# A change to a kernel

A Trainium2 kernel in raw Bass. Each change is traced through the code before it is run; then its result is given, and at the end why.

## The inputs

From the reference program:

~~~python
D_MODEL = 1024
BATCH = 1
SEQ = 256
DEPTH = 1
DEC_BATCH = 8
DEC_SEQ = 1
PAST_LEN = 2048
PAGE_SIZE = 128
C_CONF = D_MODEL
CONF_GROUPS = 16
K_CONF = 31
D_INNER = D_MODEL
SSM_HEAD_DIM = 64
N_SSM_HEADS = D_INNER // SSM_HEAD_DIM
N_SSM_GROUPS = 4
D_STATE = 128
K_SSM = 4
CHUNK = 128
CONV_DIM = D_INNER + 2 * N_SSM_GROUPS * D_STATE
D_MIX = C_CONF + D_INNER
IN_COLS = 2 * C_CONF + D_INNER + CONV_DIM + N_SSM_HEADS
N_EXPERT_GROUPS = 4
EXPERTS_PER_GROUP = 4
N_EXPERTS = N_EXPERT_GROUPS * EXPERTS_PER_GROUP
TOP_K = 2
D_FF_EXPERT = D_MODEL // 2
PLE_DIM = 256
EPS = 1e-6
kernel_name = 'hybrid_conv_ssd_hmoe_step'
~~~

The reference program's inputs, by name, type and shape:

~~~text
x_prompt: float32 [1, 256, 1024]
x_sample: float32 [8, 1, 1024]
p_prompt: float32 [1, 1, 256, 256]
p_sample: float32 [1, 8, 1, 256]
state_conf_conv: float32 [1, 8, 30, 1024]
state_ssm_conv: float32 [1, 8, 3, 2048]
state_ssm: float32 [1, 8, 16, 64, 128]
g_mix: float32 [1, 1024]
w_in: float32 [1, 1024, 5136]
conf_dw_w: float32 [1, 31, 1024]
conf_dw_b: float32 [1, 1024]
conf_ln_g: float32 [1, 1024]
conf_ln_b: float32 [1, 1024]
ssm_conv_w: float32 [1, 4, 2048]
ssm_conv_b: float32 [1, 2048]
dt_bias: float32 [1, 16]
a_log: float32 [1, 16]
d_skip: float32 [1, 16]
ssm_norm_g: float32 [1, 1024]
w_out: float32 [1, 2048, 1024]
g_ffn: float32 [1, 1024]
w_rg: float32 [1, 1024, 4]
b_rg: float32 [1, 4]
w_re: float32 [1, 1024, 16]
b_re: float32 [1, 16]
w_gate_e: float32 [1, 16, 1024, 512]
w_up_e: float32 [1, 16, 1024, 512]
w_down_e: float32 [1, 16, 512, 1024]
g_ple: float32 [1, 1024]
w_ple_gate: float32 [1, 1024, 1024]
w_ple: float32 [1, 256, 1024]
g_final: float32 [1024]
~~~

## The kernel

This version passes the check below. Parts that the changes do not touch are left out, as marked.

~~~python
from contextlib import ExitStack
import numpy as np
import concourse.bass as bass
from concourse import mybir
ALU = mybir.AluOpType
ACT = mybir.ActivationFunctionType
AX = mybir.AxisListType
F32 = mybir.dt.float32
I32 = mybir.dt.int32
P = 128
D = 1024
KD = D // P
NPR = 256
NSM = 8
T = NPR + NSM
KC = 31
KS = 4
NH = 16
HD = 64
NG = 4
NX = 16
Q = 128
NE = 16
CAP = 64
MAXQ = -(-T // CAP)
PAIRS = NE // 2
FF = 512
EPS = 1e-6
SLOT = 2048
MIXR = 4
MOER = 12
# ... lines 32 to 41 stand in the diff
_at = 0
for _n, _w in (("g_mix", 8), ("conv_b", 8), ("ln_g", 8), ("ln_b", 8), ("ssm_g", 8), ("g_ffn", 8), ("g_ple", 8),
# ... lines 44 to 46 left out
NPRM = _at
def build(nc, xT, pT, w_in, w_dt, w_out, w_moe, w_router, b_router, w_pleg, w_ple, params, hparams,
          conf_s, ssm_s, state_s, yT, conf_p_out, ssm_p_out, h_p_out, conf_s_out, ssm_s_out, h_s_out):
    with ExitStack() as ctx:
        def sb(name, shape, dt=F32):
            return ctx.enter_context(nc.sbuf_tensor(name, shape, dt))
        def sem(name):
            return ctx.enter_context(nc.semaphore(name))
        ring = sb("ring", [P, MOER, SLOT])
        h = sb("h", [P, KD, T])
        u = sb("u", [P, KD, T])
        prm = sb("prm", [P, NPRM])
        ident = sb("ident", [P, P])
        mean_k = sb("mean_k", [P, P])
# ... lines 61 to 66 stand in the diff
        xraw_s = sb("xraw_s", [P, NX, KS, NSM])
        xbc = sb("xbc", [P, NX, T])
        btok = sb("btok", [P, 2, NG, P])
        hst = sb("hst", [P, D])
        cbm = sb("cbm", [P, 2, NG, P])
        mexp = sb("mexp", [P, 2, 4, P])
# ... lines 73 to 79 stand in the diff
        htok = sb("htok", [P, 6, NH])
        chd = sb("chd", [P, KD, 16])
        dtx = sb("dtx", [P, KD, NSM])
        wdt = sb("wdt", [P, KD, NH])
        scratch = ring[:, MIXR:MOER, :].rearrange("p a b -> p (a b)")
# ... lines 85 to 90 stand in the diff
        xdt = x0[:, 0:2 * D].rearrange("p (c n) -> p c n", c=2)
        xdec = x0[:, 2 * D:4 * D].rearrange("p (c n) -> p c n", c=2)
        a0 = xbc[:, :, :].rearrange("p a b -> p (a b)")
# ... lines 94 to 105 left out
        before = c0[:, 896:1024]
# ... lines 107 to 117 left out
        tot = r0[:, 510:526]
# ... lines 119 to 128 stand in the diff
        SC = [7, 2]
# ... lines 130 to 137 stand in the diff
        stat_ready = sem("stat_ready")
        rs_ready = sem("rs_ready")
        u_ready = sem("u_ready")
        proj_ready = sem("proj_ready")
        proj_evac = sem("proj_evac")
        glu_ready = sem("glu_ready")
# ... lines 144 to 147 left out
        conv_done = sem("conv_done")
        conv_s_done = sem("conv_s_done")
        xconv_done = sem("xconv_done")
        xbc_ready = sem("xbc_ready")
        ln_mean = sem("ln_mean")
        ln_xc = sem("ln_xc")
        ln_sq = sem("ln_sq")
        ln_var = sem("ln_var")
        ln_rs = sem("ln_rs")
        ln_n = sem("ln_n")
        a_out_ready = sem("a_out_ready")
# ... lines 159 to 170 left out
        dif_ready = sem("dif_ready")
        exp_ready = sem("exp_ready")
        ea_ready = sem("ea_ready")
# ... lines 174 to 177 left out
        y_ready = sem("y_ready")
        hp_done = sem("hp_done")
# ... lines 180 to 186 left out
        y_s_ready = sem("y_s_ready")
        ycat_ready = sem("ycat_ready")
        gsq_ready = sem("gsq_ready")
# ... lines 190 to 195 stand in the diff
            ("conf_p", "ssm_p", "h_p", "conf_s", "ssm_s", "h_s", "y")]
        log_psum = sem("log_psum")
        utok_psum = sem("utok_psum")
        utok_ready = sem("utok_ready")
        r_dve = sem("r_dve")
        r_act = sem("r_act")
        assigned = sem("assigned")
        pos_psum = sem("pos_psum")
# ... lines 204 to 217 left out
        ytok_ready = sem("ytok_ready")
# ... lines 219 to 227 stand in the diff
        h_ple = sem("h_ple")
        yo_ready = sem("yo_ready")
        block = ctx.enter_context(nc.Block())
        @block.sync
        def _(sp):
# ... lines 233 to 240 stand in the diff
                src = w_in[n] if n < NWIN else w_out[n - NWIN]
                sp.dma_start(ring[:, n % MIXR, :], src).then_inc(mix_loaded[n % MIXR], 16)
            last_user = {n % MIXR: n for n in range(NWIN + NWOUT)}
            for j in range(MOER):
                s = MOE_SLOT[j]
# ... lines 246 to 252 stand in the diff
                    sp.wait_ge(snew_ready, KD)
                else:
                    sp.wait_ge(out_h_s, 16 * KD)
                    sp.wait_ge(y_s_ready, KD)
                sp.dma_start(ring[:, s, :], w_moe[0, j]).then_inc(moe_loaded[j], 16)
# ... lines 258 to 261 left out
            sp.wait_ge(routes, 1)
            end = sp.value_load(nsteps[0:1, 0:1], min_val=PAIRS, max_val=PAIRS * MAXQ)
            with sp.If(end > PAIRS):
                with sp.Fori(PAIRS, end, PAIRS) as first:
                    with sp.Fori(0, PAIRS) as pair:
# ... lines 267 to 276 stand in the diff
        def _(pool):
# ... lines 278 to 290 left out
            pool.dma_start(glu_s[:, :, 0:KC - 1, :], conf_s).then_inc(in_cs, 16)
            pool.dma_start(xraw_s[:, :, 0:KS - 1, :], ssm_s).then_inc(in_ss, 16)
            pool.dma_start(state, state_s).then_inc(in_st, 16)
            def new_states(i):
                pool.wait_ge(outer_ready, i + 1)
# ... lines 296 to 308 stand in the diff
                    pool.dma_start(ssm_s_out, xraw_s[:, :, 1:, :]).then_inc(out_ssm_s, 16)
# ... lines 310 to 312 left out
            pool.wait_ge(glu_ready, KD)
            pool.dma_start(conf_p_out, glu[:, :, NPR:]).then_inc(out_conf_p, 16)
            pool.dma_start(conf_s_out, glu_s[:, :, 1:, :]).then_inc(out_conf_s, 16)
            for i in range(2, KD):
# ... lines 317 to 326 stand in the diff
            g.iota(iota_s, [[1, P]], base=0, channel_multiplier=0, allow_small_or_imprecise_dtypes=True)
            g.iota(iota4, [[1, 4]], base=0, channel_multiplier=0, allow_small_or_imprecise_dtypes=True)\
                .then_inc(pool_self, 1)
# ... lines 330 to 338 stand in the diff
            n_self = [0]
            def link(ins):
# ... lines 341 to 359 stand in the diff
            act.wait_ge(dt_act, 1)
            a.activation(hs[:, 1, :], hs[:, 0, :], ACT.Abs).then_inc(dt_act, 1)
            act.wait_ge(dt_act, 2)
            a.activation(hs[:, 1, :], hs[:, 1, :], ACT.Exp, scale=-1.0).then_inc(dt_act, 1)
            a.activation(hp[:, 1:2], hp[:, 1:2], ACT.Exp).then_inc(dt_act, 1)
            def evacuate(s):
                kind, i = W_IN_ORDER[s]
                if kind == "g" and i >= 2:
                    act.wait_ge(glu_ready, i - 1)
                for q in range(2):
                    n = 2 * s + q
                    bank = n % 4 if s < NEARLY else n % 2
                    act.wait_ge(proj_ready, n + 1)
                    if kind == "g":
                        ins = a.activation(asg[:, q, i % 2, :], ps[:, bank, 0:T], ACT.Sigmoid if q else ACT.Copy)
                    elif kind == "x":
                        a.activation(xraw[:, 2 * i + q, KS - 1:], ps[:, bank, 0:NPR], ACT.Copy)
                        ins = a.activation(xraw_s[:, 2 * i + q, KS - 1, :], ps[:, bank, NPR:T], ACT.Copy)
# ... lines 378 to 386 stand in the diff
                        a.activation(hs[:, 4, c * Q:(c + 1) * Q], hs[:, 3, c * Q:(c + 1) * Q], ACT.Exp, scale=-1.0,
                                     bias=hs[:, 3, (c + 1) * Q - 1:(c + 1) * Q])
                    a.activation(hs[:, 4, NPR:T], hs[:, 5, NPR:T], ACT.Exp).then_inc(dt_act, 1)
            def exp_of(i):
                act.wait_ge(dif_ready, i + 1)
# ... lines 392 to 397 left out
            def decode(i):
# ... lines 399 to 406 left out
                for b in range(NSM):
                    ins = a.activation(outer[:, i % 2, b, :], ps[:, 2 + b // 4, (b % 4) * P:(b % 4 + 1) * P], ACT.Copy,
                                       scale=dtx[:, i, b:b + 1])
                ins.then_inc(outer_ready, 1)
            def keep_c(gr):
                act.wait_ge(cbc_psum, gr + 1)
                if gr >= 2:
                    act.wait_ge(y_s_ready, 2 * gr - 2)
# ... lines 415 to 421 stand in the diff
            act.wait_ge(xconv_done, NX // 2 + 1)
            a.activation(xbc[:, :, NPR:T], xbc[:, :, NPR:T], ACT.Silu).then_inc(xbc_ready, 1)
# ... lines 424 to 428 left out
            for i in range(2 * NG):
# ... lines 430 to 436 left out
                else:
# ... lines 438 to 458 stand in the diff
            a.activation(e2, t1, ACT.Exp).then_inc(r_act, 1)
            for t in range(2):
# ... lines 461 to 471 stand in the diff
                act.wait_ge(xg_psum, step + 1)
                a.activation(xg.rearrange("p (b c) n -> p b (c n)", b=2), ps[:, 5:7, :], ACT.Copy).then_inc(xg_ready, 1)
                act.wait_ge(hidt_psum, step)
                a.activation(hidt, ps[:, 2, :].rearrange("p (k n) -> p k n", k=4), ACT.Copy).then_inc(hidt_ready, 1)
# ... lines 476 to 493 stand in the diff
            tr = nc.tensor.transpose
            def mean_of(x, bank, w, n0=0, n=KD):
# ... lines 496 to 504 stand in the diff
                ins = mm(ps[0:NH, 7, 0:T], wdt[:, k, :], u[:, k, :], start=(k == 0), stop=(k == KD - 1))
            ins.then_inc(dt_ready, 1)
            def project(s):
                pe.wait_ge(mix_loaded[s % MIXR], 16 * (s // MIXR + 1))
                wv = ring[:, s % MIXR, :].rearrange("p (k n) -> p k n", k=KD)
# ... lines 510 to 516 stand in the diff
                    ins.then_inc(proj_ready, 1)
            def spread(i):
                c, gr = divmod(i, NG)
# ... lines 520 to 549 left out
            def spread_rows(m, gr, out_sem):
                if m == 12:
                    pe.wait_ge(outer_ready, 2 * gr + 2)
                elif gr:
                    pe.wait_ge(cbc_ready, gr)
# ... lines 555 to 557 left out
                for b in range(NSM):
# ... lines 559 to 565 stand in the diff
                for c in range(2):
# ... lines 567 to 597 left out
            for i in range(2 * NG):
# ... lines 599 to 603 left out
                else:
# ... lines 605 to 636 stand in the diff
                for k in range(KD):
                    ins = mm(ps[0:tn, 7, 20 * t:20 * t + 20], u[:, k, t0:t0 + tn], wr[:, k, :],
# ... lines 639 to 656 left out
            def gather():
                for c in range(KD):
                    for t, (_, tn) in enumerate(TOK):
# ... lines 660 to 665 stand in the diff
            pe.wait_ge(routes, 1)
            end = pe.value_load(nsteps[0:1, 1:2], min_val=PAIRS + 1, max_val=PAIRS * MAXQ + 1)
# ... lines 668 to 673 stand in the diff
                        for k in range(4):
                            for e in range(2):
# ... lines 676 to 678 left out
                                wv = ring[:, MOE_SLOT[j], :].rearrange("p (k n) -> p k n", k=4)
# ... lines 680 to 711 left out
# ... lines 712 to 738 stand in the diff
            n_self = [0]
            def link(ins):
                n_self[0] += 1
                ins.then_inc(dve_self, 1)
                dve.wait_ge(dve_self, n_self[0])
            def mark(ins):
# ... lines 745 to 757 stand in the diff
# ... lines 758 to 791 left out
            def decode_conv(j):
                dve.wait_ge(glu_ready, j + 1)
                pr = prod[:, 0:KC * NSM].rearrange("p (k b) -> p k b", k=KC)
                link(v.tensor_tensor(pr, glu_s[:, j], cw[:, j * KC:(j + 1) * KC].unsqueeze(2).to_broadcast([P, KC, NSM]),
                                     ALU.mult))
                link(v.tensor_reduce(cat[:, j, NPR:T], pr.rearrange("p k b -> p b k"), AX.X, ALU.add))
                v.tensor_scalar(cat[:, j, NPR:T], cat[:, j, NPR:T], par("conv_b", j), None, ALU.add)\
                    .then_inc(conv_s_done, 1)
# ... lines 800 to 818 left out
            def conv(j, k0, k1):
# ... lines 820 to 830 stand in the diff
                    if k < 2:
                        ins = v.tensor_scalar(acc, src, w, None if q else par("conv_b", j), ALU.mult,
                                              *(() if q else (ALU.add,)))
                    else:
                        dve.wait_ge(dve_self, at_tap[q])
                        ins = v.scalar_tensor_tensor(out=acc, in0=src, scalar=w, in1=acc, op0=ALU.mult, op1=ALU.add)
                    at_tap[q] = mark(ins)
# ... lines 838 to 851 stand in the diff
            v.tensor_tensor(hs[:, E, 0:NPR], hs[:, DT, 0:NPR], hs[:, DEC, 0:NPR], ALU.mult).then_inc(hrow_ready, 1)
# ... lines 853 to 908 left out
            def decode(i):
# ... lines 910 to 919 left out
                v.scalar_tensor_tensor(out=cat[:, 8 + i, NPR:T], in0=xbc[:, i, NPR:T], scalar=par("d_skip", i),
                                       in1=cat[:, 8 + i, NPR:T], op0=ALU.mult, op1=ALU.add).then_inc(y_s_ready, 1)
            dve.wait_ge(xbc_ready, NX // 2 + 1)
# ... lines 923 to 964 stand in the diff
# ... lines 965 to 1021 left out
            link(v.tensor_scalar(nr, mc, float(CAP), None, ALU.is_gt))
# ... lines 1023 to 1028 stand in the diff
                    ins = v.tensor_scalar(sel[:, t, :], iota_s, gs1[:, t, :], None, ALU.is_equal)
# ... lines 1030 to 1035 left out
            dve.wait_ge(m_out_ready, KD)
            link(make_sel())
            add_sel().then_inc(sel_ready, 1)
            dve.wait_ge(utok_psum, 3)
            v.tensor_copy(utok[0:NSM, 2, :].rearrange("p (b n) -> p b n", b=2), ps[0:NSM, 4:6, :])\
                .then_inc(utok_ready, 1)
            dve.sem_inc(sc_added[0], 1)
            dve.sem_inc(sc_added[1], 1)
            dve.sem_inc(selt_ready, 1)
            dve.wait_ge(routes, 1)
            end = dve.value_load(nsteps[0:1, 1:2], min_val=PAIRS + 1, max_val=PAIRS * MAXQ + 1)
            steps = dve.value_load(nsteps[0:1, 0:1], min_val=PAIRS, max_val=PAIRS * MAXQ)
            with dve.Fori(1, end) as step:
# ... lines 1049 to 1066 left out
                for c in range(KD):
                    dve.wait_ge(sc_psum[c % 2], 4 * step - 3 + c // 2)
                    v.tensor_tensor(h[:, c, :], h[:, c, :], ps[:, SC[c % 2], 0:T], ALU.add).then_inc(sc_added[c % 2], 1)
            dve.wait_ge(sc_added[0], 4 * steps + 1)
            dve.wait_ge(sc_added[1], 4 * steps + 1)
# ... lines 1072 to 1080 stand in the diff
    f = lambda a: np.asarray(a)
# ... lines 1082 to 1084 left out
    def slots(w, k, n):
        w = f(w)
        return w.reshape(k, P, w.shape[1] // n, n).transpose(2, 1, 0, 3).reshape(-1, P, k * n)
# ... lines 1088 to 1095 left out
    prm = [col(x["g_mix"], 8), col(x["conf_dw_b"], 8), col(x["conf_ln_g"], 8), col(x["conf_ln_b"], 8),
           col(x["ssm_norm_g"], 8), col(x["g_ffn"], 8), col(x["g_ple"], 8), col(x["g_final"], 8),
           col(np.repeat(f(x["d_skip"])[0], HD), 8), col(x["ssm_conv_b"], 16),
           feat(f(x["conf_dw_w"])[0], 8).reshape(P, -1), feat(f(x["ssm_conv_w"])[0], 16).reshape(P, -1)]
    rows = lambda a, b: np.concatenate([f(a).reshape(NPR, -1), f(b).reshape(NSM, -1)], axis=0)
    ar = {
        "xT": feat(rows(x["x_prompt"], x["x_sample"]), KD),
# ... lines 1103 to 1114 stand in the diff
        "ssm_s": feat(f(x["state_ssm_conv"])[0].transpose(1, 0, 2), NX),
# ... lines 1116 to 1144 left out
~~~

## The check

Each version is built for the chip and then run in the instruction-level simulator with its race detector on. The run must end, and the outputs must be finite and agree with the reference within bounds. A version can fail by a data race, a semaphore race, a deadlock, NaN or inf, wrong values, a read of memory that it has not written, or a refusal by the build. The simulator fills memory that was never written with NaN and refuses most reads of bytes that still belong to an earlier tile. The race detector takes semaphore waits and drains, with what follows from them, as order. Queue order serves between TensorE's matmuls and transposes, except in the row-tile case below; on another engine it does not order a compute instruction's write after an earlier compute instruction's read, whatever the distance. It also counts as data races, when nothing orders them, two engines on one PSUM bank and 32-partition quadrant, reads included; two matmuls from different row tiles of one tiling mode into one bank and quadrant; and two Pool instructions in which different Q7 cores both read or both write the same 16 partitions, the cores being counted from each operand's start partition. A wait on an engine's compute instruction covers its earlier compute instructions. Most reads of SBUF or PSUM bytes last written under another tensor's name are refused, padding included.

## Change 1, to the kernel above

~~~diff
--- before.py
+++ after.py
@@ -32,10 +32,11 @@
 NWIN = 20
 NWOUT = 8
 MOE_SLOT = [8, 4, 5, 6, 7, 9, 10, 11, 0, 1, 2, 3]
-W_IN_ORDER = [(kind, i) for g in range(4) for kind, i in (("g", g), ("x", 2 * g), ("x", 2 * g + 1))] + \
-             [("g", g) for g in range(4, 8)] + [("z", i) for i in range(4)]
-NEARLY = 12
+W_IN_ORDER = [(c[0], int(c[1])) for c in "g0 x0 x1 g1 x2 x3 g2 g3 x4 x5 g4 x6 x7 g5 g6 g7 z0 z1 z2 z3".split()]
+NEARLY = 13
 SLOT_AFTER = {0: 14, 2: 15, 4: 16, 5: 17, 6: 18, 7: 19}
+POOL_CONV = 2
+NORM_BANK = [None, 4, 0, 4, 4]
 AT = {ki: n for n, ki in enumerate(W_IN_ORDER)}
 TOK = [(0, 128), (128, 128), (256, 8)]
 PRM = {}
@@ -61,6 +62,7 @@
         mean_g = sb("mean_g", [P, P])
         causal = sb("causal", [P, P])[:, :]
         eps = sb("eps", [P, 1])
+        warm = sb("warm", [P, 12])
         glu = sb("glu", [P, KD, KC - 1 + NPR])
         cat = sb("cat", [P, 2 * KD, T])
         xraw = sb("xraw", [P, NX, KS - 1 + NPR])
@@ -73,7 +75,6 @@
         ea = sb("ea", [P, 4, P])
         prod = sb("prod", [P, 256])
         asg = sb("asg", [P, 2, 2, T])
-        lnv = asg[:, :, :, :].rearrange("p a b n -> p (a b) n")
         cdec = sb("cdec", [P, 4])
         hp = sb("hp", [NH, 2])
         hs = sb("hs", [NH, 6, T])
@@ -85,6 +86,8 @@
         state = scratch[:, 0:8192].rearrange("p (j b n) -> p j b n", j=KD, b=NSM)
         outer = scratch[:, 8192:10240].rearrange("p (q b n) -> p q b n", q=2, b=NSM)
         glu_s = scratch[:, 10240:12224].rearrange("p (j k b) -> p j k b", j=KD, k=KC)
+        part = outer[:, :, :, :].rearrange("p q b n -> p q (b n)")
+        part_sum = scratch[:, 14336:14336 + 4 * NPR]
         zs = scratch[:, 12224:12224 + KD * T].rearrange("p (j n) -> p j n", j=KD)
         cbc = scratch[:, 14336:16384].rearrange("p (q b n) -> p q b n", q=2, b=NSM)
         x0 = xraw[:, :, :].rearrange("p a b -> p (a b)")
@@ -119,10 +122,13 @@
         mc = r0[:, 526:527]
         nr = r0[:, 527:528]
         iota4 = r0[:, 528:532]
-        nsteps = sb("nsteps", [P, 2], I32)
-        pt = cat[:, 8:10, :]
-        sg = cat[:, 10:12, :]
+        nsteps = sb("nsteps", [P, 3], I32)
+        pt = btok[:, :, :, :].rearrange("p c g n -> p (c g n)")[:, 0:2 * T].rearrange("p (k n) -> p k n", k=2)
+        w_ple_k = [hst[:, :], cbm[:, :, :, :].rearrange("p c g n -> p (c g n)")]
+        pw = cat[:, 8:16, :]
+        sg = a0[:, 0:4 * T].rearrange("p (q n) -> p q n", q=4)
         yo = cat[:, 0:8, :]
+        sq2 = x0[:, 0:KD * T].rearrange("p (j n) -> p j n", j=KD)
         ps = ctx.enter_context(nc.psum_tensor("ps", [P, 8, 512], F32))
         XT = [2, 3, 5, 6]
         BC = [4, 7]
@@ -130,8 +136,9 @@
         def par(name, i=0, n=None):
             a, w = PRM[name]
             return prm[:, a + i:a + i + (1 if n is None else n)]
-        in_x, in_prm, in_h, in_dt, in_cs, in_ss, in_st, in_wr, in_p = [sem("in_" + n) for n in
-            ("x", "prm", "hparams", "wdt", "conf_s", "ssm_s", "state", "router", "ple")]
+        in_x = [sem(f"in_x{i}") for i in range(2)]
+        in_prm, in_h, in_dt, in_cs, in_ss, in_st, in_wr, in_p = [sem("in_" + n) for n in
+            ("prm", "hparams", "wdt", "conf_s", "ssm_s", "state", "router", "ple")]
         consts = sem("consts")
         mix_loaded = [sem(f"mix_loaded{i}") for i in range(MIXR)]
         sq_ready = sem("sq_ready")
@@ -190,6 +197,7 @@
         gstat = sem("gstat")
         grs = sem("grs")
         m_out_ready = sem("m_out_ready")
+        out_used = sem("out_used")
         o_psum = sem("o_psum")
         o_added = sem("o_added")
         out_conf_p, out_ssm_p, out_h_p, out_conf_s, out_ssm_s, out_h_s, out_y = [sem("out_" + n) for n in
@@ -219,9 +227,16 @@
         sc_psum = [sem(f"sc_psum{q}") for q in range(2)]
         sc_added = [sem(f"sc_added{q}") for q in range(2)]
         selw_parts = sem("selw_parts")
+        part_ready = sem("part_ready")
+        part_used = sem("part_used")
+        pconv_done = sem("pconv_done")
+        g_root = sem("g_root")
+        ln_root = sem("ln_root")
+        pw_psum = sem("pw_psum")
+        pw_ready = sem("pw_ready")
         gs_moved = sem("gs_moved")
         sel_half = sem("sel_half")
-        ple_loaded = sem("ple_loaded")
+        ple_loaded = [sem(f"ple_loaded{i}") for i in range(4)]
         gate_psum = sem("gate_psum")
         gate_sig = sem("gate_sig")
         gate_mul = sem("gate_mul")
@@ -233,8 +248,12 @@
             def read(n):
                 if n < NWIN:
                     sp.wait_ge(proj_ready, 2 * n + 2)
+                elif n < NWIN + NWOUT // 2:
+                    sp.wait_ge(out_used, n - NWIN + 1)
                 else:
-                    sp.wait_ge(o_psum, n - NWIN + 1)
+                    sp.wait_ge(o_psum, 2 * (n - NWIN - NWOUT // 2) + 2)
+            for i in range(2):
+                sp.dma_start(h[:, 4 * i:4 * i + 4, :], xT[:, 4 * i:4 * i + 4, :]).then_inc(in_x[i], 16)
             for n in range(NWIN + NWOUT):
                 if n >= MIXR:
                     read(n - MIXR)
@@ -246,7 +265,7 @@
                 if s < MIXR:
                     read(last_user[s])
                 elif s >= 9:
-                    sp.wait_ge(ycat_ready, 1)
+                    sp.wait_ge(ycat_ready, NG)
                     sp.wait_ge(out_conf_s, 16)
                     sp.wait_ge(y_s_ready, KD)
                 elif s == 8:
@@ -267,10 +286,13 @@
                         for j in range(MOER):
                             sp.wait_ge(moe_used[j], first + pair)
                             sp.dma_start(ring[:, MOE_SLOT[j], :], w_moe[pair, j]).then_inc(moe_loaded[j], 16)
-            for i in range(5):
+            for i in range(4):
                 sp.wait_ge(moe_used[i], end)
-                sp.dma_start(ring[:, MOE_SLOT[i], :], w_pleg[i] if i < 4 else w_ple).then_inc(ple_loaded, 16)
-            sp.wait_ge(out_y, 16 * KD)
+                sp.dma_start(ring[:, MOE_SLOT[i], :], w_pleg[i]).then_inc(ple_loaded[i], 16)
+            for j in range(0, KD, 2):
+                sp.wait_ge(yo_ready, j + 2)
+                sp.dma_start(yT[:, j:j + 2], yo[:, j:j + 2]).then_inc(out_y, 16)
+            sp.wait_ge(out_y, 16 * KD // 2)
             for s, n in ((out_conf_p, 1), (out_ssm_p, 1), (out_h_p, 1), (out_conf_s, 1), (out_ssm_s, 1), (out_h_s, KD)):
                 sp.wait_ge(s, 16 * n)
         @block.gpsimd
@@ -296,13 +318,30 @@
                 g.tensor_tensor(state[:, i], state[:, i], outer[:, i % 2], ALU.add).then_inc(snew_ready, 1)
                 pool.wait_ge(snew_ready, i + 1)
                 pool.dma_start(h_s_out[:, i], state[:, i]).then_inc(out_h_s, 16)
+            def add_part(q):
+                n = min(4, KC - 4 * q) * NPR
+                pool.wait_ge(part_ready, q + 1)
+                if q > 1:
+                    pool.wait_ge(part_used, q - 1)
+                g.tensor_tensor(part_sum[:, 0:n], part_sum[:, 0:n], part[:, q % 2, 0:n], ALU.add).then_inc(part_used, 1)
             pool.wait_ge(in_cs, 16)
             for j in range(KD):
                 pool.wait_ge(proj_evac, 2 * AT["g", j] + 2)
                 g.tensor_tensor(glu[:, j, KC - 1:], asg[:, 0, j % 2, 0:NPR], asg[:, 1, j % 2, 0:NPR], ALU.mult)
                 g.tensor_tensor(glu_s[:, j, KC - 1, :], asg[:, 0, j % 2, NPR:T], asg[:, 1, j % 2, NPR:T],
                                 ALU.mult).then_inc(glu_ready, 1)
-                if j == 3:
+                if j == POOL_CONV:
+                    for q in range(1, 4):
+                        add_part(q)
+                if j == POOL_CONV + 1:
+                    for q in range(4, 8):
+                        add_part(q)
+                    for n in (2 * NPR, NPR):
+                        pool.wait_ge(part_used, 7 + (n == NPR))
+                        out = part_sum[:, 0:n] if n > NPR else cat[:, POOL_CONV, 0:NPR]
+                        g.tensor_tensor(out, part_sum[:, 0:n], part_sum[:, n:2 * n], ALU.add)\
+                            .then_inc(part_used if n > NPR else pconv_done, 1)
+                if j == 4:
                     pool.wait_ge(proj_evac, 2 * NEARLY)
                     pool.dma_start(ssm_p_out, xraw[:, :, NPR:]).then_inc(out_ssm_p, 16)
                     pool.wait_ge(in_ss, 16)
@@ -317,10 +356,14 @@
                 new_states(i)
             pool.wait_ge(hp_done, NG)
             pool.dma_start(h_p_out, hst[:, :]).then_inc(out_h_p, 16)
-            pool.wait_ge(m_out_ready, KD)
+            pool.wait_ge(ln_n, 4)
             pool.wait_ge(out_conf_p, 16)
             pool.dma_start(wr, w_router).then_inc(in_wr, 16)
             pool.dma_start(br, b_router).then_inc(in_wr, 16)
+            pool.wait_ge(out_h_p, 16)
+            pool.dma_start(pt, pT).then_inc(in_p, 16)
+            for k in range(2):
+                pool.dma_start(w_ple_k[k], w_ple[k]).then_inc(in_p, 16)
             g.memset(ones, 1.0)
             g.memset(before, 1.0)
             g.memset(r0[:, 0:528], 0.0)
@@ -330,9 +373,6 @@
             pool.wait_ge(pool_self, 2)
             g.affine_select(out=before, in_=before, compare_op=ALU.is_gt, fill=0.0, base=0,
                             pattern=[[1, P]], channel_multiplier=-1).then_inc(consts, 1)
-            for j in range(KD):
-                pool.wait_ge(yo_ready, j + 1)
-                pool.dma_start(yT[:, j], yo[:, j]).then_inc(out_y, 16)
         @block.scalar
         def _(act):
             a = nc.scalar
@@ -341,19 +381,25 @@
                 n_self[0] += 1
                 ins.then_inc(act_self, 1)
                 act.wait_ge(act_self, n_self[0])
-            act.dma_start(h[:, :, :], xT).then_inc(in_x, 16)
             act.dma_start(prm[:, :], params).then_inc(in_prm, 16)
             act.dma_start(wdt[:, :, :], w_dt).then_inc(in_dt, 16)
             act.dma_start(hp[:, :], hparams).then_inc(in_h, 16)
-            act.wait_ge(in_x, 16)
-            a.activation(cat[:, 0:8, :], h[:, :, :], ACT.Square).then_inc(sq_ready, 1)
-            def inv_root(i, bank, wait_sem, out_sem, n=1):
-                act.wait_ge(wait_sem, i)
-                act.wait_ge(consts, 1)
-                link(a.activation(lnv[:, 0:n, :], ps[:, bank:bank + n, 0:T], ACT.Ln, bias=eps[:, 0:1]))
-                a.activation(ps[:, bank:bank + n, 0:T], lnv[:, 0:n, :], ACT.Exp, scale=-0.5).then_inc(out_sem, 1)
-                act.wait_ge(out_sem, i)
-            inv_root(1, 4, stat_ready, rs_ready)
+            n_warm = [0]
+            def load_table(func):
+                a.activation(warm[:, n_warm[0]:n_warm[0] + 1], eps[:, 0:1], func)
+                n_warm[0] += 1
+            def square(i, c, out):
+                a.activation(out[:, c, :], h[:, c, :], ACT.Square).then_inc(sq_ready, 1)
+            def root(i):
+                act.wait_ge(stat_ready, i)
+                o = ps[:, NORM_BANK[i], 0:T]
+                a.activation(o, o, ACT.Sqrt, bias=eps[:, 0:1]).then_inc(rs_ready, 1)
+            act.wait_ge(consts, 1)
+            load_table(ACT.Sqrt)
+            for c in range(KD):
+                act.wait_ge(in_x[c // 4], 16)
+                square(1, c, cat)
+            root(1)
             act.wait_ge(dt_ready, 1)
             act.wait_ge(in_h, 16)
             a.activation(hs[:, 0, :], ps[0:NH, 7, 0:T], ACT.Identity, bias=hp[:, 0:1]).then_inc(dt_act, 1)
@@ -378,9 +424,26 @@
                     else:
                         ins = a.activation(zs[:, 2 * i + q, :], ps[:, bank, 0:T], ACT.Silu)
                     ins.then_inc(proj_evac, 1)
+            def products(q):
+                act.wait_ge(glu_ready, POOL_CONV + 1)
+                act.wait_ge(in_prm, 16)
+                if q >= 3:
+                    act.wait_ge(part_used, q - 2)
+                for k in range(4 * q, min(4 * q + 4, KC)):
+                    dst = part[:, q % 2] if q else part_sum
+                    src, w = glu[:, POOL_CONV, k:k + NPR], par("conv_w", POOL_CONV * KC + k)
+                    out = dst[:, (k - 4 * q) * NPR:(k - 4 * q + 1) * NPR]
+                    if k == 0:
+                        ins = a.activation(out, src, ACT.Identity, scale=w, bias=par("conv_b", POOL_CONV))
+                    else:
+                        ins = a.activation(out, src, ACT.Copy, scale=w)
+                ins.then_inc(part_ready, 1)
             act.wait_ge(pool_self, 1)
+            batches = {6: (0,), 7: (1, 2), 8: (3, 4), 9: (5, 6), 10: (7,)}
             for s in range(NEARLY):
                 evacuate(s)
+                for q in batches.get(s, ()):
+                    products(q)
                 if s == 5:
                     act.wait_ge(dt_dve, 1)
                     for c in range(2):
@@ -415,7 +478,6 @@
                 a.activation(cbc[:, gr % 2].rearrange("p (a b) n -> p a (b n)", a=2), ps[:, 2:4, :], ACT.Copy)\
                     .then_inc(cbc_ready, 1)
             evacuate(NEARLY)
-            evacuate(NEARLY + 1)
             for m in range(0, NX, 2):
                 act.wait_ge(xconv_done, m // 2 + 1)
                 a.activation(xbc[:, m:m + 2, 0:NPR], xbc[:, m:m + 2, 0:NPR], ACT.Silu).then_inc(xbc_ready, 1)
@@ -438,21 +500,31 @@
                     keep_c(i // 2)
                 if i in SLOT_AFTER:
                     evacuate(SLOT_AFTER[i])
+            load_table(ACT.Sqrt)
+            for gr in range(NG):
+                act.wait_ge(ycat_ready, gr + 1)
+                a.activation(u[:, 2 * gr:2 * gr + 2, :], cat[:, 8 + 2 * gr:10 + 2 * gr, :], ACT.Square)\
+                    .then_inc(gsq_ready, 1)
+            for gr in range(NG):
+                act.wait_ge(gstat, gr + 1)
+                o = ps[:, 3 + gr, 0:T]
+                a.activation(o, o, ACT.Sqrt, bias=eps[:, 0:1]).then_inc(g_root, 1)
             act.wait_ge(ln_xc, 1)
             act.wait_ge(out_conf_p, 16)
             a.activation(glu[:, :, 0:T], cat[:, 0:8, :], ACT.Square).then_inc(ln_sq, 1)
-            inv_root(1, 2, ln_var, ln_rs)
-            act.wait_ge(ln_n, 1)
+            act.wait_ge(ln_var, 1)
+            a.activation(ps[:, 7, 0:T], ps[:, 7, 0:T], ACT.Sqrt, bias=eps[:, 0:1]).then_inc(ln_root, 1)
+            load_table(ACT.Silu)
             for j in range(KD):
+                act.wait_ge(ln_n, j // 2 + 1)
                 a.activation(cat[:, j, :], cat[:, j, :], ACT.Silu, scale=par("ln_g", j), bias=par("ln_b", j))\
                     .then_inc(a_out_ready, 1)
-            act.wait_ge(ycat_ready, 1)
-            a.activation(u[:, :, :], cat[:, 8:16, :], ACT.Square).then_inc(gsq_ready, 1)
-            inv_root(1, 0, gstat, grs, n=NG)
-            act.wait_ge(o_added, KD)
-            a.activation(cat[:, 0:8, :], h[:, :, :], ACT.Square).then_inc(sq_ready, 1)
-            inv_root(2, 4, stat_ready, rs_ready)
-            act.dma_start(pt, pT).then_inc(in_p, 16)
+            load_table(ACT.Sqrt)
+            for c in range(KD):
+                act.wait_ge(o_added, c + 1)
+                square(2, c, sq2)
+            root(2)
+            load_table(ACT.Exp)
             act.wait_ge(r_dve, 1)
             a.activation(gexp, gd, ACT.Exp).then_inc(r_act, 1)
             act.wait_ge(r_dve, 2)
@@ -461,11 +533,15 @@
                 act.wait_ge(utok_psum, t + 1)
                 a.activation(utok[:, t, :].rearrange("p (b n) -> p b n", b=2), ps[:, 2 * t:2 * t + 2, :], ACT.Copy)\
                     .then_inc(utok_ready, 1)
+            for j in range(KD):
+                act.wait_ge(pw_psum, j + 1)
+                a.activation(pw[:, j, :], ps[:, 7 * (j % 2), 0:T], ACT.Copy).then_inc(pw_ready, 1)
+            load_table(ACT.Silu)
             act.wait_ge(xg_psum, 1)
             a.activation(xg.rearrange("p (b c) n -> p b (c n)", b=2), ps[:, 5:7, :], ACT.Copy).then_inc(xg_ready, 1)
             act.wait_ge(routes, 1)
             end = act.value_load(nsteps[0:1, 1:2], min_val=PAIRS + 1, max_val=PAIRS * MAXQ + 1)
-            steps = act.value_load(nsteps[0:1, 0:1], min_val=PAIRS, max_val=PAIRS * MAXQ)
+            before_last = act.value_load(nsteps[0:1, 2:3], min_val=4 * PAIRS - 2, max_val=4 * PAIRS * MAXQ - 2)
             with act.Fori(1, end) as step:
                 act.wait_ge(gate_done, step)
                 a.activation(silu_e, ps[:, 0, :], ACT.Silu).then_inc(silu_ready, 1)
@@ -476,18 +552,26 @@
                 act.wait_ge(down_done, step)
                 a.activation(ysb.rearrange("p (b c) n -> p b (c n)", b=2), ps[:, 3:5, :], ACT.Copy)\
                     .then_inc(ytok_ready, 1)
-            act.wait_ge(sc_added[0], 4 * steps + 1)
-            act.wait_ge(sc_added[1], 4 * steps + 1)
-            a.activation(cat[:, 0:8, :], h[:, :, :], ACT.Square).then_inc(sq_ready, 1)
-            inv_root(3, 4, stat_ready, rs_ready)
+            load_table(ACT.Sqrt)
+            for c in range(KD):
+                act.wait_ge(sc_added[c % 2], before_last + c // 2)
+                square(3, c, cat)
+            root(3)
+            load_table(ACT.Sigmoid)
             for j in range(KD):
                 act.wait_ge(gate_psum, j + 1)
-                if j >= 2:
-                    act.wait_ge(h_ple, j - 1)
-                a.activation(sg[:, j % 2, :], ps[:, j % 2, 0:T], ACT.Sigmoid).then_inc(gate_sig, 1)
+                if j >= 4:
+                    act.wait_ge(gate_mul, j - 3)
+                    act.wait_ge(h_ple, j - 3)
+                a.activation(sg[:, j % 4, :], ps[:, j % 4, 0:T], ACT.Sigmoid).then_inc(gate_sig, 1)
+                if j == KD - 1:
+                    load_table(ACT.Sqrt)
+                if j:
+                    act.wait_ge(h_ple, j)
+                    square(4, j - 1, cat)
             act.wait_ge(h_ple, KD)
-            a.activation(cat[:, 0:8, :], h[:, :, :], ACT.Square).then_inc(sq_ready, 1)
-            inv_root(4, 4, stat_ready, rs_ready)
+            square(4, KD - 1, cat)
+            root(4)
         @block.tensor
         def _(pe):
             mm = nc.tensor.matmul
@@ -496,9 +580,14 @@
                 for k in range(n):
                     ins = mm(ps[:, bank, 0:T], w[:, :], x[:, n0 + k, 0:T], start=(k == 0), stop=(k == n - 1))
                 return ins
+            def mean_square(i, x, c):
+                pe.wait_ge(sq_ready, KD * (i - 1) + c + 1)
+                ins = mm(ps[:, NORM_BANK[i], 0:T], mean_k[:, :], x[:, c, :], start=(c == 0), stop=(c == KD - 1))
+                if c == KD - 1:
+                    ins.then_inc(stat_ready, 1)
             pe.wait_ge(consts, 1)
-            pe.wait_ge(sq_ready, 1)
-            mean_of(cat, 4, mean_k).then_inc(stat_ready, 1)
+            for c in range(KD):
+                mean_square(1, cat, c)
             pe.wait_ge(in_dt, 16)
             for k in range(KD):
                 pe.wait_ge(u_ready, k + 1)
@@ -510,7 +599,7 @@
                 for q in range(2):
                     n = 2 * s + q
                     if n >= 4:
-                        pe.wait_ge(proj_evac, n - 3 if s <= NEARLY else n - 1)
+                        pe.wait_ge(proj_evac, n - 3 if s < NEARLY else n - 1)
                     for k in range(KD):
                         ins = mm(ps[:, n % (4 if s < NEARLY else 2), 0:T], wv[:, k, q * P:(q + 1) * P], u[:, k, :],
                                  start=(k == 0), stop=(k == KD - 1))
@@ -559,7 +648,7 @@
                     ins = mm(ps[:, 2 + b // 4, (b % 4) * P:(b % 4 + 1) * P],
                              xbc[:, m + gr, NPR + b:NPR + b + 1].to_broadcast([P, P]), ident[:, :], start=True, stop=True)
                 ins.then_inc(out_sem, 1)
-            for s in range(NEARLY + 2):
+            for s in range(NEARLY + 1):
                 project(s)
             pe.wait_ge(hrow_ready, 1)
             for v, row in enumerate((2, 1, 0)):
@@ -605,32 +694,43 @@
                     spread_rows(12, i // 2, cbc_psum)
                 if i in SLOT_AFTER:
                     project(SLOT_AFTER[i])
-            pe.wait_ge(conv_done, KD)
+            pe.wait_ge(conv_done, KD - 1)
+            pe.wait_ge(pconv_done, 1)
             pe.wait_ge(conv_s_done, KD)
+            pe.wait_ge(ea_ready, NG)
+            pe.wait_ge(dif_ready, 2 * NG)
+            mean_of(cat, 7, mean_k).then_inc(ln_mean, 1)
             pe.wait_ge(cbc_ready, NG)
-            mean_of(cat, 2, mean_k).then_inc(ln_mean, 1)
-            pe.wait_ge(ln_sq, 1)
-            mean_of(glu, 2, mean_k).then_inc(ln_var, 1)
-            pe.wait_ge(gsq_ready, 1)
-            pe.wait_ge(ln_n, 1)
+            pe.wait_ge(y_ready, 2 * NG)
+            pe.wait_ge(hp_done, NG)
+            for gr in range(NG):
+                pe.wait_ge(gsq_ready, gr + 1)
+                mean_of(u, 3 + gr, mean_g, n0=2 * gr, n=2).then_inc(gstat, 1)
+            def w_out_half(n, hf):
+                s = NWIN + 4 * hf + n // 2
+                pe.wait_ge(mix_loaded[s % MIXR], 16 * (s // MIXR + 1))
+                wv = ring[:, s % MIXR, :].rearrange("p (k n) -> p k n", k=KD)
+                for k in range(KD):
+                    if n == 0:
+                        pe.wait_ge(a_out_ready if hf else m_out_ready, k + 1)
+                    ins = mm(ps[:, n, 0:T], wv[:, k, (n % 2) * P:(n % 2 + 1) * P], cat[:, 8 * (1 - hf) + k, :],
+                             start=(hf == 0 and k == 0), stop=(hf == 1 and k == KD - 1))
+                    if k == KD - 1 and n % 2 and hf == 0:
+                        ins.then_inc(out_used, 1)
+                return ins
             pe.wait_ge(proj_evac, 2 * NWIN)
-            for gr in range(NG):
-                ins = mean_of(u, gr, mean_g, n0=2 * gr, n=2)
-            ins.then_inc(gstat, 1)
             for n in range(KD):
-                s = NWIN + n
-                pe.wait_ge(mix_loaded[s % MIXR], 16 * (s // MIXR + 1))
-                if n == 0:
-                    pe.wait_ge(a_out_ready, KD)
-                    pe.wait_ge(m_out_ready, KD)
-                if n >= 4:
-                    pe.wait_ge(o_added, n - 3)
-                wv = ring[:, s % MIXR, :].rearrange("p (k n) -> p k n", k=16)
-                for k in range(16):
-                    ins = mm(ps[:, 4 + n % 4, 0:T], wv[:, k, :], cat[:, k, :], start=(k == 0), stop=(k == 15))
-                ins.then_inc(o_psum, 1)
-            pe.wait_ge(sq_ready, 2)
-            mean_of(cat, 4, mean_k).then_inc(stat_ready, 1)
+                if n == KD - 1:
+                    pe.wait_ge(ln_n, 4)
+                w_out_half(n, 0)
+                if n == 2:
+                    pe.wait_ge(ln_sq, 1)
+                    mean_of(glu, 7, mean_k).then_inc(ln_var, 1)
+            for n in range(KD + 2):
+                if n < KD:
+                    w_out_half(n, 1).then_inc(o_psum, 1)
+                if n >= 2:
+                    mean_square(2, sq2, n - 2)
             pe.wait_ge(in_wr, 32)
             pe.wait_ge(u_ready, 2 * KD)
             for t, (t0, tn) in enumerate(TOK):
@@ -660,6 +760,16 @@
                         ins = mm(ps[:, 5 + c // 4, (c % 4) * P:(c % 4 + 1) * P], utok[0:tn, t, c * P:(c + 1) * P],
                                  sel[0:tn, t, :], start=(t == 0), stop=(t == 2))
                 ins.then_inc(xg_psum, 1)
+            pe.wait_ge(in_p, 16 * 3)
+            pe.wait_ge(assigned, 1)
+            pe.wait_ge(utok_ready, 1)
+            for j in range(KD):
+                if j >= 2:
+                    pe.wait_ge(pw_ready, j - 1)
+                for k in range(2):
+                    ins = mm(ps[:, 7 * (j % 2), 0:T], w_ple_k[k][:, j * P:(j + 1) * P], pt[:, k, :], start=(k == 0),
+                             stop=(k == 1))
+                ins.then_inc(pw_psum, 1)
             pe.wait_ge(utok_ready, 3)
             pe.wait_ge(sel_ready, 1)
             gather()
@@ -668,6 +778,7 @@
             steps = pe.value_load(nsteps[0:1, 0:1], min_val=PAIRS, max_val=PAIRS * MAXQ)
             with pe.Fori(1, end) as step:
                 pe.wait_ge(xg_ready, step)
+                pe.wait_ge(pw_ready, KD)
                 pe.wait_ge(selt_ready, step)
                 for gu in range(2):
                     for hf in range(2):
@@ -712,27 +823,24 @@
                 for c in range(KD):
                     pe.wait_ge(sc_added[c % 2], 4 * step - 3 + c // 2)
                     mm(ps[:, SC[c % 2], 0:T], ysb[:, c, :], selt, start=True, stop=True).then_inc(sc_psum[c % 2], 1)
-            pe.wait_ge(sq_ready, 3)
             pe.wait_ge(ytok_ready, steps)
-            mean_of(cat, 4, mean_k).then_inc(stat_ready, 1)
-            pe.wait_ge(ple_loaded, 16 * 5)
-            pe.wait_ge(in_p, 16)
+            for c in range(KD):
+                mean_square(3, cat, c)
             pe.wait_ge(sc_added[1], 4 * steps + 1)
-            wp = ring[:, MOE_SLOT[4], :].rearrange("p (k n) -> p k n", k=2)
             for j in range(KD):
-                if j >= 2:
-                    pe.wait_ge(gate_mul, j - 1)
-                for k in range(2):
-                    mm(ps[:, 2 + j % 2, 0:T], wp[:, k, j * P:(j + 1) * P], pt[:, k, :], start=(k == 0), stop=(k == 1))
-                if j == 0:
-                    pe.wait_ge(u_ready, 3 * KD)
+                pe.wait_ge(ple_loaded[j // 2], 16)
+                if j >= 4:
+                    pe.wait_ge(gate_sig, j - 3)
                 wv = ring[:, MOE_SLOT[j // 2], :].rearrange("p (k n) -> p k n", k=KD)
                 for k in range(KD):
-                    ins = mm(ps[:, j % 2, 0:T], wv[:, k, (j % 2) * P:(j % 2 + 1) * P], u[:, k, :],
+                    pe.wait_ge(u_ready, 2 * KD + k + 1)
+                    ins = mm(ps[:, j % 4, 0:T], wv[:, k, (j % 2) * P:(j % 2 + 1) * P], u[:, k, :],
                              start=(k == 0), stop=(k == KD - 1))
                 ins.then_inc(gate_psum, 1)
-            pe.wait_ge(sq_ready, 4)
-            mean_of(cat, 4, mean_k).then_inc(stat_ready, 1)
+                if j >= 3:
+                    mean_square(4, cat, j - 3)
+            for c in range(KD - 3, KD):
+                mean_square(4, cat, c)
         @block.vector
         def _(dve):
             v = nc.vector
@@ -745,13 +853,16 @@
                 n_self[0] += 1
                 ins.then_inc(dve_self, 1)
                 return n_self[0]
-            def normed(out, gain, i, out_sem, wait=True):
+            def normed(out, gain, i, out_sem):
+                rs = ps[:, NORM_BANK[i], 0:T]
                 dve.wait_ge(rs_ready, i)
+                link(v.reciprocal(rs, rs))
                 for j in range(KD):
-                    v.scalar_tensor_tensor(out=out[:, j, :], in0=h[:, j, :], scalar=par(gain, j), in1=ps[:, 4, 0:T],
+                    v.scalar_tensor_tensor(out=out[:, j, :], in0=h[:, j, :], scalar=par(gain, j), in1=rs,
                                            op0=ALU.mult, op1=ALU.mult).then_inc(out_sem, 1)
             dve.wait_ge(in_prm, 16)
-            dve.wait_ge(in_x, 16)
+            dve.wait_ge(in_x[0], 16)
+            dve.wait_ge(in_x[1], 16)
             normed(u, "g_mix", 1, u_ready)
             X, E, DT, ACS, DEC, A = range(6)
             dve.wait_ge(dt_act, 4)
@@ -820,11 +931,11 @@
                 if k0 == 0:
                     dve.wait_ge(glu_ready, j + 1)
                     if j:
-                        dve.wait_ge(conv_done, j)
+                        dve.wait_ge(conv_done, j - (j > POOL_CONV))
                     if j > 4:
                         dve.wait_ge(conv_s_done, j)
-                    if j > 5:
-                        dve.wait_ge(y_s_ready, 2 * (j - 5))
+                    if j > 6:
+                        dve.wait_ge(y_s_ready, 2 * (j - 6))
                 for k in range(k0, k1):
                     src, w, q = glu[:, j, k:k + NPR], par("conv_w", j * KC + k), k % 2
                     acc = prod[:, :] if q else cat[:, j, 0:NPR]
@@ -838,14 +949,14 @@
                 if k1 == KC:
                     dve.wait_ge(dve_self, at_tap[0])
                     v.tensor_tensor(cat[:, j, 0:NPR], cat[:, j, 0:NPR], prod[:, :], ALU.add).then_inc(conv_done, 1)
-            for q in range(4):
-                conv(q, 0, KC)
+            for q, j in enumerate((0, 1, 3, 4)):
+                conv(j, 0, KC)
                 conv_x(4 * q)
                 conv_x(4 * q + 2)
             dve.wait_ge(conv_done, 4)
             decode_conv_x()
             dve.wait_ge(xconv_done, 9)
-            for j in range(4):
+            for j in range(5):
                 decode_conv(j)
                 dve.wait_ge(conv_s_done, j + 1)
             dve.wait_ge(dt_act, 5)
@@ -923,42 +1034,54 @@
             v.tensor_tensor(dtx[:, :, :], xbc[:, 0:KD, NPR:T], chd[:, :, 0:8], ALU.mult).then_inc(dtx_ready, 1)
             difference(0)
             for i in range(2 * NG):
-                j = 4 + i // 2
+                j = 5 + i // 2
                 cuts = [0, 8, 16] if i % 2 == 0 else [16, 24, KC]
                 if i == NG:
                     dve.wait_ge(st_ready, NG)
                 if i + 1 < 2 * NG:
                     difference(i + 1)
-                conv(j, cuts[0], cuts[1])
+                if j < KD:
+                    conv(j, cuts[0], cuts[1])
                 spread_done(i)
-                conv(j, cuts[1], cuts[2])
+                if j < KD:
+                    conv(j, cuts[1], cuts[2])
                 take(i)
                 if i % 2:
-                    dve.wait_ge(conv_done, j + 1)
-                    decode_conv(j)
+                    if j < KD:
+                        dve.wait_ge(conv_done, j)
+                        decode_conv(j)
                     if i >= 3:
-                        dve.wait_ge(conv_s_done, j + 1)
+                        dve.wait_ge(conv_s_done, min(j + 1, KD))
                         decode(i - 3)
                         decode(i - 2)
+            def gate_y(gr):
+                dve.wait_ge(y_s_ready, 2 * gr + 2)
+                v.tensor_tensor(cat[:, 8 + 2 * gr:10 + 2 * gr, :], cat[:, 8 + 2 * gr:10 + 2 * gr, :],
+                                zs[:, 2 * gr:2 * gr + 2, :], ALU.mult).then_inc(ycat_ready, 1)
+            dve.wait_ge(proj_evac, 2 * NWIN)
+            dve.wait_ge(y_ready, 2 * NG)
+            for gr in range(3):
+                gate_y(gr)
             decode(6)
             decode(7)
-            dve.wait_ge(y_s_ready, KD)
+            gate_y(3)
             dve.wait_ge(ln_mean, 1)
             v.tensor_tensor(cat[:, 0:8, :], cat[:, 0:8, :],
-                            ps[:, 2, 0:T].unsqueeze(1).to_broadcast([P, KD, T]), ALU.subtract).then_inc(ln_xc, 1)
-            dve.wait_ge(proj_evac, 2 * NWIN)
-            v.tensor_tensor(cat[:, 8:16, :], cat[:, 8:16, :], zs, ALU.mult).then_inc(ycat_ready, 1)
-            dve.wait_ge(ln_rs, 1)
-            v.tensor_tensor(cat[:, 0:8, :], cat[:, 0:8, :],
-                            ps[:, 2, 0:T].unsqueeze(1).to_broadcast([P, KD, T]), ALU.mult).then_inc(ln_n, 1)
-            dve.wait_ge(ycat_ready, 1)
-            dve.wait_ge(grs, 1)
-            for j in range(KD):
-                v.scalar_tensor_tensor(out=cat[:, 8 + j, :], in0=cat[:, 8 + j, :], scalar=par("ssm_g", j),
-                                       in1=ps[:, j // 2, 0:T], op0=ALU.mult, op1=ALU.mult).then_inc(m_out_ready, 1)
+                            ps[:, 7, 0:T].unsqueeze(1).to_broadcast([P, KD, T]), ALU.subtract).then_inc(ln_xc, 1)
+            for gr in range(NG):
+                dve.wait_ge(g_root, gr + 1)
+                link(v.reciprocal(ps[:, 3 + gr, 0:T], ps[:, 3 + gr, 0:T]))
+                for j in (2 * gr, 2 * gr + 1):
+                    v.scalar_tensor_tensor(out=cat[:, 8 + j, :], in0=cat[:, 8 + j, :], scalar=par("ssm_g", j),
+                                           in1=ps[:, 3 + gr, 0:T], op0=ALU.mult, op1=ALU.mult).then_inc(m_out_ready, 1)
+            dve.wait_ge(ln_root, 1)
+            link(v.reciprocal(ps[:, 7, 0:T], ps[:, 7, 0:T]))
+            for j in range(0, KD, 2):
+                v.tensor_tensor(cat[:, j:j + 2, :], cat[:, j:j + 2, :],
+                                ps[:, 7, 0:T].unsqueeze(1).to_broadcast([P, 2, T]), ALU.mult).then_inc(ln_n, 1)
             for n in range(KD):
                 dve.wait_ge(o_psum, n + 1)
-                v.tensor_tensor(h[:, n, :], h[:, n, :], ps[:, 4 + n % 4, 0:T], ALU.add).then_inc(o_added, 1)
+                v.tensor_tensor(h[:, n, :], h[:, n, :], ps[:, n, 0:T], ALU.add).then_inc(o_added, 1)
             dve.wait_ge(o_added, KD)
             normed(u, "g_ffn", 2, u_ready)
             dve.wait_ge(consts, 2)
@@ -1023,6 +1146,7 @@
             for r in range(2, MAXQ):
                 link(v.scalar_tensor_tensor(out=nr, in0=mc, scalar=float(CAP * r), in1=nr, op0=ALU.is_gt, op1=ALU.add))
             v.tensor_scalar(nsteps[:, 0:1], nr, float(PAIRS), float(PAIRS), ALU.mult, ALU.add)
+            v.tensor_scalar(nsteps[:, 2:3], nr, 4.0 * PAIRS, 4.0 * PAIRS - 2, ALU.mult, ALU.add)
             v.tensor_scalar(nsteps[:, 1:2], nr, float(PAIRS), float(PAIRS + 1), ALU.mult, ALU.add).then_inc(routes, 1)
             def make_sel():
                 for t in range(3):
@@ -1072,9 +1196,9 @@
             normed(u, "g_ple", 3, u_ready)
             for j in range(KD):
                 dve.wait_ge(gate_sig, j + 1)
-                v.tensor_tensor(sg[:, j % 2, :], sg[:, j % 2, :], ps[:, 2 + j % 2, 0:T], ALU.mult).then_inc(gate_mul, 1)
+                v.tensor_tensor(sg[:, j % 4, :], sg[:, j % 4, :], pw[:, j, :], ALU.mult).then_inc(gate_mul, 1)
                 dve.wait_ge(gate_mul, j + 1)
-                v.tensor_tensor(h[:, j, :], h[:, j, :], sg[:, j % 2, :], ALU.add).then_inc(h_ple, 1)
+                v.tensor_tensor(h[:, j, :], h[:, j, :], sg[:, j % 4, :], ALU.add).then_inc(h_ple, 1)
             dve.wait_ge(h_ple, KD)
             normed(yo, "g_final", 4, yo_ready)
 def _layout(x):
@@ -1103,12 +1227,12 @@
         "pT": feat(rows(x["p_prompt"], x["p_sample"]), 2),
         "w_in": slots(np.concatenate([by_kind[kind][:, i] for kind, i in W_IN_ORDER], axis=1), KD, 256),
         "w_dt": f(dt).reshape(KD, P, NH).transpose(1, 0, 2),
-        "w_out": slots(f(x["w_out"])[0], 16, P),
+        "w_out": np.concatenate([slots(f(x["w_out"])[0][half], KD, 256) for half in (slice(D, None), slice(0, D))]),
         "w_moe": np.concatenate([gu, down], axis=1),
         "w_router": np.concatenate([f(x["w_rg"])[0], f(x["w_re"])[0]], axis=1).reshape(KD, P, 20).transpose(1, 0, 2),
         "b_router": np.broadcast_to(np.concatenate([f(x["b_rg"])[0], f(x["b_re"])[0]]), (P, 20)),
         "w_pleg": slots(f(x["w_ple_gate"])[0], KD, 256),
-        "w_ple": slots(f(x["w_ple"])[0], 2, D)[0],
+        "w_ple": f(x["w_ple"])[0].reshape(2, P, D),
         "params": np.concatenate(prm, axis=1),
         "hparams": np.stack([f(x["dt_bias"])[0], f(x["a_log"])[0]], axis=1),
         "conf_s": feat(f(x["state_conf_conv"])[0].transpose(1, 0, 2), KD),
~~~

### Trace

1. Hunks in order.
- `W_IN_ORDER`, `NEARLY` 12→13, `POOL_CONV`, `NORM_BANK`.
- New tile `warm`; `lnv` removed.
- Views `part` (over `outer`) and `part_sum` (over `cbc`).
- `nsteps` 3 wide; `pt` in `btok`, `w_ple_k` in `hst`/`cbm`, `pw` in `cat[8:16]`, `sg` in `xbc`, `sq2` in `xraw`.
- Semaphores split (`in_x`, `ple_loaded`) or added (`out_used`, `part_*`, `pconv_done`, `g_root`, `ln_root`, `pw_*`).
- SP: loads `h`, new `read`, stores `yT` in pairs.
- Pool: sums for conv channel 2; router loads behind `ln_n` 4; earlier `pt` and `w_ple` loads.
- Act: Sqrt roots, products, per-chunk squares, `pw` copies.
- PE: per-chunk mean squares, w_out in two halves over eight banks, early PLE product.
- DVE: reciprocals, conv renumbering, `gate_y`, `nsteps[:, 2]`. Host: w_out and w_ple layouts.

2. Space. The printed tiles per partition are: ring 98304, h and u 16896, glu 9152, cat 16896, xraw 16576, xraw_s 2048, xbc 16896, btok/hst/cbm/mexp 16384, ea/prod/asg 7296, hs 6336, htok/chd/dtx/wdt 1664, four 512-byte matrices 2048, and prm. Its columns are 9×8+16+248+64 = 400, so 1600 bytes. With small tiles this is about 212130 of about 212,800. The change adds 48+4 bytes, which fits the printed total; tiles on hidden lines cannot be added.

3. Projection banks. Slots 0..12 use `n % 4`, so n=24, 25 are banks 0, 1. Slot 13 has n=26 in bank 0, waiting `proj_evac` 25, which covers n=24; n=27 waits 26. In the early phase n waits n-3, covering n-4. The `s < NEARLY` edit is needed and correct.

4. First norm. Act waits `consts`, then `in_x[c // 4]`, and increments `sq_ready` once a chunk. PE waits `KD * (i - 1) + c + 1`, 1..8, into bank 4; `stat_ready` comes once, on c=7. Act takes Sqrt in place, and DVE's linked `reciprocal` precedes its use. A VectorE fp32 PSUM write with one PSUM input is legal. `load_table` runs nine times on twelve columns, reading `eps` after `consts`.

5. Pool conv, first trips. `products(0)` follows slot 6 (g2) and waits `glu_ready` 3. Products 1 and 2 fill halves 1 and 0. `add_part(1)` waits `part_ready` 2. Product 3 waits `part_used` 1 and rewrites half 1; product 4 waits 2. Products 5, 6 and 7 wait 3, 4 and 5.

Can this cycle? Product 4, after slot 8, needs only adds 1 and 2, whose products are done. Pool's adds 4..7 follow j=3, whose g3 was evacuated at slot 7. Slot 10 (g4) needs `glu_ready` 3, so there is no cycle. The last product has three taps (28..30) and n=768, so no stale column is read. Folding waits 7, then 8, and writes `cat[:, 2, 0:NPR]`. Bias enters once, at k=0.

6. Reuse of `outer` and `cbc` by Act's `decode(0)` and `keep_c(0)`: is Pool finished? Act's own last products wait shows only `part_used` 5. However Act waits `xconv_done, NX // 2 + 1`; the last of those DVE instructions follows `conv(4)`, which waited `glu_ready` 5. Pool raises that after the folding, and a wait on an engine's compute instruction covers its earlier compute instructions. Closed.

7. Conv numbering. Order is 0,1,3,4, then 5,6,7 at i=0,2,4. `j - (j > POOL_CONV)` gives 2,3,4,5,6 for j=3..7, each equal to finished convs. `conv(7)` waits `y_s_ready` 2, made by `decode(0)` and `decode(1)` at i=3. At i=7 the wait is `min(9, 8)`. `conv(6)` needs slot 14, evacuated after Act's i=0; `conv(7)` needs slot 15 after i=2. Printed lines show no return wait on those convs; the interior of the spread code is left out.

8. Gates. DVE now waits `proj_evac` 40 before decode 6 and 7. Act's slot 19 follows `keep_c(3)`, which needs `y_s_ready` 4, done at i=5. That wait can be met.

9. Layer norm and group norm. PE's mean in bank 7 waits `conv_done` 7, `pconv_done`, `conv_s_done`, `ea_ready` and `dif_ready`. Group statistics take banks 3..6 after `cbc_ready`, `y_ready` and `hp_done`. DVE subtracts bank 7 while PE uses others. The second mean at n==2 waits `ln_sq`, hence after the subtract.

10. Output projection. `w_out_half(0, 0)` waits all eight `m_out_ready`, so banks 3..6 are free before use; bank 7 waits `ln_n` 4, whose chain starts at n==2, earlier in PE order. Each bank keeps one open group: start at half 0, stop at half 1. The Trainium skill says `first_mm` clears only its own bank's bits, so separate banks do not disturb each other. Slots 20..23 release by `out_used` 1..4; slot 24 waits `o_psum` 2. The host puts rows D.. first, matching `cat[8 + k]`.

Norm 2 writes bank 0 after `sq_ready` 9, which follows DVE's read of bank 0. `sq2` lies in `xraw`, whose matmul uses precede `o_psum`.

11. Router setup. `ln_n` 4 comes after all `m_out_ready` on DVE and after `ln_var`, so it is no weaker. `hst` waits `out_h_p`; `in_p` is awaited at its full 48. Do `ones`, `before` or `r0` overlap `cbm`, `btok` or `hst`? The bases of `c0` and `r0` are left out, so no fault can be claimed.

12. Early PLE. Banks 0 and 7 wait `utok_ready` 1 and `assigned`; j≥2 waits `pw_ready` j-1. The MoE loop waits `pw_ready` 8. The bank of the position sum is on hidden lines. `pw` stays in `cat[8:16]`; the printed MoE lines write no `cat`.

13. MoE end. With S steps, c=0 needs 1+4(S-1)+1 = 4S-2, and c=7 needs 4S+1. `nsteps[:, 2]` = 32nr+30 with S=8nr+8: 4S-2. Exact; its write precedes the instruction that raises `routes`.

14. Tail. Gate banks `j % 4` wait `gate_sig` j-3. `sg` reuse waits `gate_mul` and `h_ple`. PE's `mean_square(4, cat, 0)` after j=3 needs Act's square after j=1, already reachable. Bank 4 is free, since j=0 waits `u_ready` 24. The final squares overwrite `cat` after `stat_ready` 3. Four `yT` DMAs give 64 = 16*8//2.

15. No printed line gives a fault. The riskiest access is the Pool's use of `outer`/`cbc` against Act's later writes, closed by `xconv_done` 9 through `glu_ready` 5. Hidden aliases remain the doubt, with a data race the likeliest alternative. The forecast is a pass.

Verdict before the run: it passes the check (chance of passing: 69 in 100).

### Result

The version failed with a semaphore race.

~~~text
SemaphoreRace: DVE (I-3581) increments semaphore 183:utok_ready from 2 to 3 and is not ordered after PE (I-1999)'s wait for it >= 1, which can be met by Activation (I-921) (incremented it to 1) and also by this update: on hardware the wait may pass after either.
~~~

## Trying a fix

The message pairs DVE's increment of `utok_ready` from 2 to 3 with PE's wait for 1, which Activation's first increment can meet. The change added `pe.wait_ge(utok_ready, 1)` before the early PLE product, to know that Activation has copied banks 0 and 1. DVE waits `utok_psum` 3 and then copies banks 4 and 5 with its own increment of the same semaphore. Nothing puts that increment after Activation's copies or after PE's wait, so it may arrive first and release PE while bank 0 is still being read. The old wait for 3 counted every increment. A repair can order DVE's increment after the first one of Activation. A DVE wait for 2, which only Activation's two copies can meet, supplies this. Raising PE's wait to 3 would also serve, but would hold the early product behind DVE's selection work.

~~~diff
--- before.py
+++ after.py
@@ -1162,4 +1162,5 @@
             add_sel().then_inc(sel_ready, 1)
             dve.wait_ge(utok_psum, 3)
+            dve.wait_ge(utok_ready, 2)
             v.tensor_copy(utok[0:NSM, 2, :].rearrange("p (b n) -> p b n", b=2), ps[0:NSM, 4:6, :])\
                 .then_inc(utok_ready, 1)
~~~

DVE's increment now follows both of Activation's, so PE's wait for 1 can be met only by Activation's first copy. Activation's copies need `utok_psum` 1 and 2 and the router handshakes that DVE has already served, so no cycle appears, and the final count stays 3. No space is added. The remaining risk is a second fault that this one hid, most likely bank 7 against the position sum, whose bank is on left-out lines, or an alias there. Chance of passing: 66 in 100.

The patched version passed the check.

The pass confirms that the patch cures the fault and keeps the early PLE product, though the patched version was not run on a chip. A DVE wait for 1 would have been enough. The wait for 2 also gives up any overlap of DVE's copy with Activation's second one. The forecast's "the router handshakes that DVE has already served" rests on left-out DVE lines, so it was a guess. The run showed no second fault.

## Why change 1 failed

A wait for at least a count tolerates an increment that it did not count if that increment is ordered after the wait, or after the increments that it counted. DVE's had neither order. Before the change the only printed PE wait on this semaphore asked for the full total, so the order of the producers did not matter.

A run on a chip could go wrong: if DVE came first, PE could write bank 0 while Activation still had to read it. The Trainium skill's PSUM page says such an overlap raises a collision and corrupts the read; a later read would find overwritten data (not run).

The trace in hindsight. Step 12 stopped short: "Banks 0 and 7 wait `utok_ready` 1 and `assigned`" names the waits rightly, but the step did not ask whether the count of 1 proves Activation's copy of banks 0 and 1, and did not list who increments the semaphore.

Both producers are printed, and DVE's line stands outside change 1. The retained `pe.wait_ge(utok_ready, 3)` shows that three increments were expected, one more than Activation's loop gives. Asking which increment could be the first would have exposed the race.

Step 15 was false where it said "No printed line gives a fault". It named the Pool's use of `outer` and `cbc` as the riskiest access; the unexamined partial wait was riskier.

To carry over. When a change adds a wait for a partial count, or an increment to a semaphore that has such a wait, list every increment of it on every engine. Check that each one the wait does not count is ordered after the wait or after the increments that it counts. A wait for the full total is safe with several producers where a lower threshold may not be.
